# Opening of the kernel: first norm's squares split over Scalar and Vector and summed by TensorE, first weight splits interleaved, late constant loads issued later

A Trainium2 kernel in raw Bass, reviewed for correctness before it was run.

## The reference

~~~python
import math
import jax
import jax.numpy as jnp
from jax import lax
import numpy as np
D_MODEL = 1024
BATCH = 1
SEQ = 2048
DEPTH = 1
DEC_BATCH = 8
DEC_SEQ = 4
PAST_LEN = 16384
PAGE_SIZE = 128
D_MIX = D_MODEL
CONV_CH = D_MIX // 2
CONV_WIDTH = 31
CONV_GROUPS = 4
MLSTM_HEADS = 4
MLSTM_WIDTH = D_MIX - CONV_CH
MLSTM_HEAD_DIM = MLSTM_WIDTH // MLSTM_HEADS
MLSTM_CHUNK = 64
D_FF = ((8 * D_MODEL // 3 + 127) // 128) * 128
FFN_CONV_WIDTH = 3
PLE_DIM = 256
EPS = 1e-6
OFF_Q = 2 * CONV_CH
OFF_K = OFF_Q + MLSTM_WIDTH
OFF_V = OFF_K + MLSTM_WIDTH
OFF_O = OFF_V + MLSTM_WIDTH
OFF_I = OFF_O + MLSTM_WIDTH
OFF_F = OFF_I + MLSTM_HEADS
IN_COLS = OFF_F + MLSTM_HEADS
kernel_name = "hymba_conformer_mlstm_convffn_step"
def rmsnorm(x, g):
    xf = x.astype(jnp.float32)
    y = xf * lax.rsqrt(jnp.mean(xf * xf, axis=-1, keepdims=True) + EPS)
    return (y * g.astype(jnp.float32)).astype(x.dtype)
def group_layernorm(x, g, b, groups):
    shp = x.shape
    xf = x.astype(jnp.float32).reshape(*shp[:-1], groups, shp[-1] // groups)
    mu = jnp.mean(xf, axis=-1, keepdims=True)
    var = jnp.mean(jnp.square(xf - mu), axis=-1, keepdims=True)
    y = ((xf - mu) * lax.rsqrt(var + EPS)).reshape(shp)
    return (y * g.astype(jnp.float32) + b.astype(jnp.float32)).astype(x.dtype)
def causal_dwconv(u, buf, w, b):
    width = w.shape[0]
    u_ext = jnp.concatenate([buf.astype(u.dtype), u], axis=1)
    y = lax.conv_general_dilated(
        u_ext, w[:, None, :].astype(u.dtype), window_strides=(1,), padding="VALID",
        dimension_numbers=("NWC", "WIO", "NWC"), feature_group_count=u.shape[-1])
    new_buf = u_ext[:, u_ext.shape[1] - (width - 1):]
    return y + b.astype(u.dtype), new_buf
def mlstm_chunkwise(q, k, v, i_pre, f_pre, C0, n0, m0):
    B, S, H, DH = q.shape
    L = math.gcd(S, MLSTM_CHUNK)
    NC = S // L
    def to_chunks(a):
        return jnp.swapaxes(a.reshape(B, NC, L, *a.shape[2:]), 0, 1)
    log_f = jax.nn.log_sigmoid(f_pre)
    causal = jnp.tril(jnp.ones((L, L), dtype=bool))
    def step(carry, inp):
        C, n, m = carry
        qc, kc, vc, ic, lfc = inp
        bcum = jnp.swapaxes(jnp.cumsum(lfc, axis=1), 1, 2)
        ih = jnp.swapaxes(ic, 1, 2)
        d = bcum[:, :, :, None] - bcum[:, :, None, :] + ih[:, :, None, :]
        d = jnp.where(causal, d, -jnp.inf)
        inter = bcum + m[:, :, None]
        m_t = jnp.maximum(inter, jnp.max(d, axis=-1))
        w_intra = jnp.exp(d - m_t[..., None])
        w_inter = jnp.exp(inter - m_t)
        s = jnp.einsum("blhd,bshd->bhls", qc, kc) * w_intra
        num = (jnp.einsum("bhls,bshe->bhle", s, vc)
               + jnp.einsum("blhd,bhde->bhle", qc, C) * w_inter[..., None])
        den = jnp.sum(s, axis=-1) + jnp.einsum("blhd,bhd->bhl", qc, n) * w_inter
        h = num / jnp.maximum(jnp.abs(den), jnp.exp(-m_t))[..., None]
        b_last = bcum[:, :, -1]
        g = b_last[..., None] - bcum + ih
        m_new = jnp.maximum(b_last + m, jnp.max(g, axis=-1))
        decay = jnp.exp(b_last + m - m_new)
        ws = jnp.exp(g - m_new[..., None])
        C_new = decay[..., None, None] * C + jnp.einsum("bhs,bshd,bshe->bhde", ws, kc, vc)
        n_new = decay[..., None] * n + jnp.einsum("bhs,bshd->bhd", ws, kc)
        return (C_new, n_new, m_new), jnp.swapaxes(h, 1, 2)
    (C1, n1, m1), hs = lax.scan(
        step, (C0, n0, m0),
        (to_chunks(q), to_chunks(k), to_chunks(v), to_chunks(i_pre), to_chunks(log_f)))
    h = jnp.swapaxes(hs, 0, 1).reshape(B, S, H, DH)
    return h, C1, n1, m1
def trunk_layer(x, p, conv_buf, C0, n0, m0, ffn_buf,
                g_mix_pre, w_in, b_igate, b_fgate, w_conv_mix, b_conv_mix, g_conv_norm,
                b_conv_norm, g_mlstm_norm, w_out, g_mix_post, g_ffn_pre, w_up, w_conv_ffn,
                b_conv_ffn, w_down, g_ffn_post, g_ple, w_ple, w_ple_gate):
    B, S, _ = x.shape
    f32 = jnp.float32
    h = rmsnorm(x, g_mix_pre)
    z = h @ w_in
    a = z[..., :CONV_CH] * jax.nn.sigmoid(z[..., CONV_CH:OFF_Q])
    a, conv_buf_new = causal_dwconv(a, conv_buf, w_conv_mix, b_conv_mix)
    a = jax.nn.silu(group_layernorm(a, g_conv_norm, b_conv_norm, CONV_GROUPS))
    def heads(t):
        return t.reshape(B, S, MLSTM_HEADS, MLSTM_HEAD_DIM).astype(f32)
    q = heads(z[..., OFF_Q:OFF_K]) * (MLSTM_HEAD_DIM ** -0.5)
    k = heads(z[..., OFF_K:OFF_V])
    v = heads(z[..., OFF_V:OFF_O])
    i_pre = z[..., OFF_I:OFF_F].astype(f32) + b_igate.astype(f32)
    f_pre = z[..., OFF_F:IN_COLS].astype(f32) + b_fgate.astype(f32)
    hm, C1, n1, m1 = mlstm_chunkwise(q, k, v, i_pre, f_pre,
                                     C0.astype(f32), n0.astype(f32), m0.astype(f32))
    mu = jnp.mean(hm, axis=-1, keepdims=True)
    var = jnp.mean(jnp.square(hm - mu), axis=-1, keepdims=True)
    hm = ((hm - mu) * lax.rsqrt(var + EPS)).reshape(B, S, MLSTM_WIDTH) * g_mlstm_norm.astype(f32)
    hm = (hm * jax.nn.sigmoid(z[..., OFF_O:OFF_I].astype(f32))).astype(x.dtype)
    mix = jnp.concatenate([a, hm], axis=-1) @ w_out
    x = x + rmsnorm(mix, g_mix_post)
    up = rmsnorm(x, g_ffn_pre) @ w_up
    up, ffn_buf_new = causal_dwconv(up, ffn_buf, w_conv_ffn, b_conv_ffn)
    f = jax.nn.gelu(up[..., :D_FF], approximate=True) * up[..., D_FF:]
    x = x + rmsnorm(f @ w_down, g_ffn_post)
    x = x + (p @ w_ple) * jax.nn.sigmoid(rmsnorm(x, g_ple) @ w_ple_gate)
    return (x, conv_buf_new, C1.astype(C0.dtype), n1.astype(n0.dtype), m1.astype(m0.dtype),
            ffn_buf_new)
def setup_inputs(seed: int = 0) -> dict:
    key = jax.random.key(seed)
    ks = jax.random.split(key, 32)
    nrm = jax.random.normal
    f32 = jnp.float32
    def gain(kk, n):
        return 1.0 + 0.05 * nrm(kk, (DEPTH, n), f32)
    return {
        "x_prompt": nrm(ks[0], (BATCH, SEQ, D_MODEL), f32),
        "x_sample": nrm(ks[1], (DEC_BATCH, DEC_SEQ, D_MODEL), f32),
        "p_prompt": nrm(ks[2], (DEPTH, BATCH, SEQ, PLE_DIM), f32),
        "p_sample": nrm(ks[3], (DEPTH, DEC_BATCH, DEC_SEQ, PLE_DIM), f32),
        "state_conv_mix": 0.5 * nrm(ks[4], (DEPTH, DEC_BATCH, CONV_WIDTH - 1, CONV_CH), f32),
        "state_mlstm_C": 0.3 * nrm(ks[5], (DEPTH, DEC_BATCH, MLSTM_HEADS, MLSTM_HEAD_DIM, MLSTM_HEAD_DIM), f32),
        "state_mlstm_n": 0.5 * jnp.abs(nrm(ks[6], (DEPTH, DEC_BATCH, MLSTM_HEADS, MLSTM_HEAD_DIM), f32)),
        "state_mlstm_m": nrm(ks[7], (DEPTH, DEC_BATCH, MLSTM_HEADS), f32),
        "state_conv_ffn": nrm(ks[8], (DEPTH, DEC_BATCH, FFN_CONV_WIDTH - 1, 2 * D_FF), f32),
        "g_mix_pre": gain(ks[9], D_MODEL),
        "w_in": nrm(ks[10], (DEPTH, D_MODEL, IN_COLS), f32) * D_MODEL ** -0.5,
        "b_igate": 0.1 * nrm(ks[11], (DEPTH, MLSTM_HEADS), f32),
        "b_fgate": 3.0 + 0.5 * nrm(ks[12], (DEPTH, MLSTM_HEADS), f32),
        "w_conv_mix": nrm(ks[13], (DEPTH, CONV_WIDTH, CONV_CH), f32) * CONV_WIDTH ** -0.5,
        "b_conv_mix": 0.02 * nrm(ks[14], (DEPTH, CONV_CH), f32),
        "g_conv_norm": gain(ks[15], CONV_CH),
        "b_conv_norm": 0.02 * nrm(ks[16], (DEPTH, CONV_CH), f32),
        "g_mlstm_norm": gain(ks[17], MLSTM_WIDTH),
        "w_out": nrm(ks[18], (DEPTH, D_MIX, D_MODEL), f32) * D_MIX ** -0.5,
        "g_mix_post": gain(ks[19], D_MODEL),
        "g_ffn_pre": gain(ks[20], D_MODEL),
        "w_up": nrm(ks[21], (DEPTH, D_MODEL, 2 * D_FF), f32) * D_MODEL ** -0.5,
        "w_conv_ffn": nrm(ks[22], (DEPTH, FFN_CONV_WIDTH, 2 * D_FF), f32) * FFN_CONV_WIDTH ** -0.5,
        "b_conv_ffn": 0.02 * nrm(ks[23], (DEPTH, 2 * D_FF), f32),
        "w_down": nrm(ks[24], (DEPTH, D_FF, D_MODEL), f32) * D_FF ** -0.5,
        "g_ffn_post": gain(ks[25], D_MODEL),
        "g_ple": gain(ks[26], D_MODEL),
        "w_ple": nrm(ks[27], (DEPTH, PLE_DIM, D_MODEL), f32) * PLE_DIM ** -0.5,
        "w_ple_gate": nrm(ks[28], (DEPTH, D_MODEL, D_MODEL), f32) * D_MODEL ** -0.5,
    }
def reference(x_prompt, x_sample, p_prompt, p_sample, state_conv_mix, state_mlstm_C,
              state_mlstm_n, state_mlstm_m, state_conv_ffn,
              g_mix_pre, w_in, b_igate, b_fgate, w_conv_mix, b_conv_mix, g_conv_norm,
              b_conv_norm, g_mlstm_norm, w_out, g_mix_post, g_ffn_pre, w_up, w_conv_ffn,
              b_conv_ffn, w_down, g_ffn_post, g_ple, w_ple, w_ple_gate):
    bp = x_prompt.shape[0]
    st_dtype = state_mlstm_C.dtype
    zc = jnp.zeros((bp, CONV_WIDTH - 1, CONV_CH), x_prompt.dtype)
    zC = jnp.zeros((bp, MLSTM_HEADS, MLSTM_HEAD_DIM, MLSTM_HEAD_DIM), st_dtype)
    zn = jnp.zeros((bp, MLSTM_HEADS, MLSTM_HEAD_DIM), st_dtype)
    zm = jnp.zeros((bp, MLSTM_HEADS), st_dtype)
    zf = jnp.zeros((bp, FFN_CONV_WIDTH - 1, 2 * D_FF), x_prompt.dtype)
    xp, xs = x_prompt, x_sample
    pc, pC, pn, pm, pf = [], [], [], [], []
    sc, sC, sn, sm, sf = [], [], [], [], []
    for l in range(DEPTH):
        params = (g_mix_pre[l], w_in[l], b_igate[l], b_fgate[l], w_conv_mix[l], b_conv_mix[l],
                  g_conv_norm[l], b_conv_norm[l], g_mlstm_norm[l], w_out[l], g_mix_post[l],
                  g_ffn_pre[l], w_up[l], w_conv_ffn[l], b_conv_ffn[l], w_down[l], g_ffn_post[l],
                  g_ple[l], w_ple[l], w_ple_gate[l])
        xp, c1, C1, n1, m1, f1 = trunk_layer(xp, p_prompt[l], zc, zC, zn, zm, zf, *params)
        pc.append(c1); pC.append(C1); pn.append(n1); pm.append(m1); pf.append(f1)
        xs, c2, C2, n2, m2, f2 = trunk_layer(
            xs, p_sample[l], state_conv_mix[l], state_mlstm_C[l], state_mlstm_n[l],
            state_mlstm_m[l], state_conv_ffn[l], *params)
        sc.append(c2); sC.append(C2); sn.append(n2); sm.append(m2); sf.append(f2)
    conv_mix_prompt = jnp.stack(pc)
    mlstm_C_prompt = jnp.stack(pC)
    mlstm_n_prompt = jnp.stack(pn)
    mlstm_m_prompt = jnp.stack(pm)
    conv_ffn_prompt = jnp.stack(pf)
    conv_mix_sample = jnp.stack(sc)
    mlstm_C_sample = jnp.stack(sC)
    mlstm_n_sample = jnp.stack(sn)
    mlstm_m_sample = jnp.stack(sm)
    conv_ffn_sample = jnp.stack(sf)
    return (xp, xs, conv_mix_prompt, mlstm_C_prompt, mlstm_n_prompt, mlstm_m_prompt,
            conv_ffn_prompt, conv_mix_sample, mlstm_C_sample, mlstm_n_sample, mlstm_m_sample,
            conv_ffn_sample)
_drawn_inputs = setup_inputs
def setup_inputs(seed=0):
    import zlib
    import numpy as np
    out = dict(_drawn_inputs(seed))
    spreads = {}
    factors = {'b_conv_mix': 2.679, 'b_conv_norm': 4.698, 'b_conv_ffn': 3.649, 'g_ple': 23.189}
    for name, (base, spread) in spreads.items():
        noise = np.random.default_rng([zlib.crc32(name.encode()), seed]).standard_normal(out[name].shape)
        drawn = base * np.exp(spread * noise) if base else spread * noise
        out[name] = jnp.asarray(drawn.astype(out[name].dtype))
    for name, factor in factors.items():
        out[name] = (out[name] * factor).astype(out[name].dtype)
    return out
~~~

## The kernel before

This version passed the check below.

Parts that the change does not touch are left out, as marked.

~~~python
from contextlib import ExitStack
import numpy as np
import concourse.bass as bass
from concourse import mybir
ALU = mybir.AluOpType
ACT = mybir.ActivationFunctionType
F32 = mybir.dt.float32
F32R = mybir.dt.float32r
BF16 = mybir.dt.bfloat16
P = 128
D = 1024
KD = D // P
SEQ, DEC_B, DEC_S = 2048, 8, 4
SAMP = DEC_B * DEC_S
TOK = SEQ + SAMP
NBLK = 5
T = TOK // NBLK
TP = T - SAMP
NCH = 4
GATES = 36
LC = T // NCH
LL = TP // NCH
CW = 31
CT = 4
H = 4
DF = 2816
FT = DF // P
FH = FT // 2
PLE = 2
EPS = 1e-6
E1 = P + 1
GROUPS = 108
UNITS = 108
FRONT = 12
EARLY = 8
LATE = FRONT - EARLY
G_OUT, G_EARLY = 24, 32
TAIL = 2
RAW = 2
RING = 3
FIN = [("ple", i) for i in range(KD)] + [("gate", i) for i in range(KD)]
# ... lines 42 to 54 left out
AT = {last: Places(last) for last in (False, True)}
# ... lines 56 to 78 left out
USED_UP = {last: used_up(last) for last in (False, True)}
# ... lines 80 to 95 left out
UNIT_ENDS = {last: unit_ends(last) for last in (False, True)}
PARTS = len(UNIT_ENDS[False][1])
SPLITS = UNITS
W_EARLY, W_LATE, W_FIN = 86, 94, 98
SPLIT_UNITS = [u for u in range(FRONT + UNITS)
               if not G_EARLY <= u < G_EARLY + EARLY and not AT[False].u_next <= u < AT[False].u_fin]
SPLIT_NTH = {u: r for r, u in enumerate(SPLIT_UNITS)}
assert len(SPLIT_UNITS) == SPLITS
SPLIT_ON_VECTOR = [SPLIT_NTH[u + RING] for first in (AT[False].u_dna, AT[False].u_dnb) for u in range(first, first + FH)
# ... lines 105 to 123 left out
def stores_before(u):
    return sum(split_at(r) % RING == u % RING and split_at(r) < u for r in range(SPLITS))
def stores_until(row):
    u = row - W_EARLY
    return u % RING, sum(v % RING == u % RING for v in range(u + 1))
VEC = {}
# ... lines 130 to 135 left out
NVEC = _at
MIX = [("g", 12), ("g", 13), ("rows", 0), ("g", 14), ("A", 0), ("g", 15), ("B", 0), ("g", 16), ("C", 0),
# ... lines 138 to 140 left out
MIX_MID = MIX[:MIX.index(("half", 0))] + [
    ("root", 1), ("early", 0), ("B", 3), ("C", 3), ("early", 1), ("root", 2), ("T2", 1), ("half", 0), ("half", 1),
    ("more", 0), ("T2", 2), ("more", 1)]
MIX_FIRST = [("g", 12), ("g", 13), ("rows", 0), ("g", 14), ("A", 0), ("g", 15), ("B", 0), ("g", 16), ("C", 0),
# ... lines 145 to 148 left out
TURNS_FIRST = {18: {2: ("T1", 0), 6: ("T1", 1)}, 20: {5: ("T1", 2), 6: ("T1", 3)},
               22: {3: ("T2", 0), 6: ("T2", 1)}, 23: {2: ("T2", 2), 5: ("T2", 3)}}
MIX_LAST = [step for step in MIX if step != ("T2", 0)]
MIX_LAST.insert(MIX_LAST.index(("A", 2)) + 1, ("T2", 0))
TURNS, TURNS_LAST = {"T1": 17, "T2": 20}, {"T1": 17, "T2": 21}
BEGUN = (1, 2)
TAPS = ([(0, k) for k in range(8)] + [(0, 8)] + [tap for n in range(22) for tap in ((0, 9 + n), (1, 1 + n))]
        + [tap for n in range(4) for tap in ((1, 23 + 2 * n), (3, n), (1, 24 + 2 * n), (2, n + 1))]
        + [tap for k in range(5, CW) for tap in ((2, k), (3, k - 1))] + [(3, CW - 1)])
TAPS_FRONT = (0, 8, 22, 36, 52)
TURN_ENDS = (52, 86, 91, 99, 106, 111, 122)
BANK_END = {0: CW - 1, 1: CW - 1, 2: 16, 3: CW - 1}
assert len(TAPS) == TURN_ENDS[-1] == CT * CW - len(BEGUN) and TAPS.index((2, BANK_END[2])) < TURN_ENDS[2] + 4
BATCHES = ((0, 1, 2, 3), (4, 5, 6), (7,))
Y_PIECES = ((0, 4), (4, 6), (6, 7), (7, 8))
PIECES = (0, 32, 64)
MASK_ROWS = ((4, 0, 28), (36, 28, 28), (68, 56, 60), (0, 116, 4), (32, 120, 4), (64, 124, 4))
class Signal:
    def __init__(self, sem, per, ring=0, unit=1):
        self.sem, self.per, self.ring, self.unit = sem, per, ring, unit
    def done(self, blk, k):
        return blk * (self.per * self.unit) + (self.ring + k) * self.unit
    def free(self, blk, j):
        return blk * (self.per * self.unit) + (j + 1) * self.unit
def hymba_layer(nc, t):
    ctx = ExitStack()
    with ctx:
        def sb(name, shape, dt=F32):
            return ctx.enter_context(nc.sbuf_tensor(name, shape, dt))
        def signal(name, per, ring=0, unit=1):
            return Signal(ctx.enter_context(nc.semaphore(name)), per, ring, unit)
        with nc.sbuf_tensor("f_split", [P, FH, 2, T], F32R) as f:
# ... lines 181 to 209 left out
        out = out_room[:, :].rearrange("p (k t) -> p k t", k=KD)
        v1 = out_room[:, 0:5 * E1].rearrange("p (c e) -> p c e", e=E1)
        k_tok = out_room[:, 5 * E1:5 * E1 + 5 * P].rearrange("p (c e) -> p c e", e=P)
        q_dec = out_room[:, 5 * (E1 + P):5 * (E1 + P) + DEC_B * (SAMP + DEC_S)]
        mixf = out_room[:, 4 * T:8 * T].rearrange("p (c t) -> p c t", c=4)
        conv_tok = f_room[:, 16 * T:16 * T + CT * 4 * P].rearrange("p (c n e) -> p c n e", c=CT, e=P)
        w_raw_room = w_raw[:, :, :].rearrange("p r e -> p (r e)")
        wv_dec_a = w_raw_room[:, DEC_B * E1:(DEC_B + 6) * E1].rearrange("p (b e) -> p b e", e=E1)
        k_dec = w_raw_room[0:SAMP, (DEC_B + 6) * E1:(DEC_B + 6) * E1 + P]
        a_in_dec = w_raw_room[0:SAMP, (DEC_B + 6) * E1 + P:(DEC_B + 6) * E1 + P + SAMP]
        wv_dec_b = mix_room[:, 1680 + DEC_B * E1:1680 + (DEC_B + 2) * E1].rearrange("p (b e) -> p b e", e=E1)
        sq = temp_room[:, 0:4 * T].rearrange("p (r t) -> p r t", r=4)
        hf = temp_room[:, 4 * T:8 * T].rearrange("p (r t) -> p r t", r=4)
        h_tok = temp_room[:, 0:H * 5 * E1].rearrange("p (h c e) -> p h c e", h=H, e=E1)
        wexp = temp_room[:, H * 5 * E1:H * 5 * E1 + T]
        ext = temp_room[:, 0:4 * 434].rearrange("p (r s t) -> p r s t", r=2, s=2)
        wv = mix_room[:, 0:4 * E1].rearrange("p (c e) -> p c e", e=E1)
        c_st = mix_room[:, 516:516 + 4 * E1].rearrange("p (c e) -> p c e", e=E1)
        inter = mix_room[:, 1032:1032 + 5 * E1].rearrange("p (c e) -> p c e", e=E1)
        c_homes = (mix_room[:, 1680:1680 + DEC_B * E1], rows[:, 0:4, :].rearrange("p r t -> p (r t)")[:, 0:DEC_B * E1],
                   w_raw_room[:, 0:DEC_B * E1], f_room[:, 16 * T:16 * T + DEC_B * E1])
        c_dec = [home.rearrange("p (b e) -> p b e", e=E1) for home in c_homes]
        gelu_out = mix_room[:, 0:3 * 434].rearrange("p (r t) -> p r t", r=3)
        ple_t = out
        p_last = h[:, 0:PLE]
# ... lines 235 to 246 left out
        sq_next = (mix_room[:, 4 * T:5 * T], mix_room[:, 6 * T:7 * T], f_room[:, 21 * T:22 * T])
        def x_next(i, mid=False):
            return x_next_a[:, i, :] if i < 4 else x_next_w[:, i - 4, :] if mid else x_next_b[:, i - 4, :]
        row_i, row_f, row_t, row_b, row_u = (rows[0:H, n, :] for n in range(5))
# ... lines 251 to 272 left out
        proj = [ctx.enter_context(nc.psum_tensor(f"proj{i}", [P, 512], F32)) for i in range(2)]
        m0, m1, m2, m3, m4, m5 = (ctx.enter_context(nc.psum_tensor(f"m{i}", [P, 512], F32)) for i in range(6))
# ... lines 275 to 284 left out
        s_raw = [[signal(f"s_raw{i}_{part}", UNITS // RAW, unit=16) for part in range(2)] for i in range(RAW)]
        raw_parts = (slice(0, KD * P // 2), slice(KD * P // 2, KD * P))
        s_hi = signal("s_hi", UNITS)
        s_w = [signal(f"s_w{i}", UNITS // RING, unit=16) for i in range(RING)]
        s_kept = [signal(f"s_kept{i}", 0, unit=16) for i in range(RING)]
        s_x = signal("s_x", 1, unit=16)
        s_xna = signal("s_xna", 1, unit=16)
        s_xnb = signal("s_xnb", 1, unit=16)
        s_p = signal("s_p", 1, unit=16)
        s_yout = signal("s_yout", 1, ring=1, unit=32)
        s_proj = signal("s_proj", GROUPS)
        s_evac = signal("s_evac", GROUPS, ring=2)
        s_sq = signal("s_sq", 40)
        s_squse = signal("s_squse", 40, ring=4)
        s_total = signal("s_total", 5)
        s_std = signal("s_std", 5)
        s_rstd = signal("s_rstd", 5)
        s_rb = signal("s_rb", 5)
        s_hf = signal("s_hf", 24)
        s_hhi = signal("s_hhi", 32)
        s_h = signal("s_h", 32)
        s_hread = signal("s_hread", 2 * (KD - 1))
        s_xres = signal("s_xres", 16)
        s_begun = signal("s_begun", 0)
        s_vtok = signal("s_vtok", 0)
# ... lines 310 to 372 left out
        w_kept = nc.dram_tensor("w_kept", [UNITS, P, 2 * KD * P], F32, kind="Internal").ap()
# ... lines 374 to 377 left out
        def _(sp):
            homes = {"vecs": vecs[:, :], "ident": ident[:, :]}
            late_homes = {"reset": reset[:, :, :], "w_gates": out_room[:, 2 * T:2 * T + KD * P], "b_gates": b_gates, "m_dec0": m_dec0}
            sp.dma_start(x_next_a, t["x"][0, :, 0:4]).then_inc(s_xna.sem, 16)
            sp.dma_start(x_next_b, t["x"][0, :, 4:8]).then_inc(s_xnb.sem, 16)
            for name, home in homes.items():
                sp.dma_start(home, t["consts"][name]).then_inc(s_const.sem, 16)
            def split_done(r):
                u = split_at(r)
                sp.wait_ge(s_w[u % RING].sem, s_w[u % RING].done(0, u // RING + 1))
            def load_raw(r):
                for part, cols in enumerate(raw_parts):
                    if r >= RAW:
                        u = split_at(r - RAW)
                        sp.wait_ge(s_w[u % RING].sem, s_w[u % RING].done(0, u // RING + 1) - (0 if part else 8))
                    sp.dma_start(w_raw[:, r % RAW, cols], t["w_units"][source_of(split_at(r), False)][:, cols]).then_inc(
                        s_raw[r % RAW][part].sem, 16)
            def keep(r):
                split_done(r)
                u = split_at(r)
                sp.dma_start(w_kept[source_of(u, False)], w[:, u % RING, :, :].bitcast(F32).rearrange("p s e -> p (s e)")).then_inc(
                    s_kept[u % RING].sem, 16)
            def kept(u):
                sp.wait_ge(s_kept[u % RING].sem, 16 * stores_before(u))
            def used(blk, last, u):
                back = UNITS if u < FRONT else 0
                ends, parts, _ = UNIT_ENDS[last and not back]
                if u + back in parts:
                    sp.wait_ge(s_part.sem, s_part.done(blk, parts[u] + 1))
                else:
                    sp.wait_ge(s_proj.sem, s_proj.done(blk, ends[u + back][0] - back + 1))
            def load_split(blk, last, u, mid=False):
                used(blk, last, u - RING)
                sp.dma_start(w[:, u % RING, :, :].bitcast(F32).rearrange("p s e -> p (s e)"), w_kept[source_of(u, last, mid)]).then_inc(
                    s_w[u % RING].sem, 16)
            for r in range(RAW):
                load_raw(r)
            for name, home in late_homes.items():
                sp.dma_start(home, t["consts"][name]).then_inc(s_late.sem, 16)
            for at, row, n in MASK_ROWS:
                sp.dma_start(out_room[at:at + n, 0:2 * T], t["consts"]["mask"][row:row + n]).then_inc(s_late.sem, 16)
                sp.dma_start(ident_room[at:at + n, :], t["consts"]["ident"][row:row + n]).then_inc(s_late.sem, 16)
            for at in PIECES:
                sp.dma_start(sel_room[at:at + H, :, :], t["consts"]["sel"]).then_inc(s_late.sem, 16)
            def load_kept(u):
                kept(u)
                slot, stores = stores_until(source_of(u, False))
                sp.wait_ge(s_kept[slot].sem, 16 * stores)
                load_split(0, False, u)
            def ready_behind(r):
                return range(split_at(r - RAW) + 1, split_at(r - RAW + 1)) if r < SPLITS else ()
            for r in range(RAW, SPLITS):
                ready = ready_behind(r)
                for u in ready[:1]:
                    load_kept(u)
                if not ready and not ready_behind(r + 1):
                    load_raw(r)
                keep(r - RAW)
                for u in ready[1:2]:
                    load_kept(u)
                if ready:
                    load_raw(r - 1)
                for u in ready[2:]:
                    load_kept(u)
                if ready:
                    load_raw(r)
            def load_next(blk, u):
                sp.wait_ge(s_proj.sem, s_proj.done(blk, UNIT_ENDS[False][0][UNITS + u - RING][0] + 1))
                sp.dma_start(w[:, u % RING, :, :].bitcast(F32).rearrange("p s e -> p (s e)"), w_kept[source_of(u, False, True)]).then_inc(
                    s_w[u % RING].sem, 16)
            keep(SPLITS - 2)
            for u in range(FRONT, FRONT + RING):
                kept(UNITS + u)
                load_next(0, u)
                if u == FRONT:
                    keep(SPLITS - 1)
            with sp.Fori(1, NBLK - 1) as blk:
                for u in range(FRONT + RING, FRONT + UNITS):
                    load_split(blk, False, u, mid=True)
# ... lines 457 to 459 left out
            def final(dst, src):
                sp.dma_start(dst, src).then_inc(s_end.sem, 16)
            for u in range(FRONT + RING, UNITS):
                load_split(last_blk, True, u)
                if u == 2 * FRONT - 4:
                    sp.wait_ge(s_gluuse.sem, s_gluuse.done(last_blk - 1, 8))
                    final(t["conv_mix_p"], a_ext[:, :, TP:TP + CW - 1])
                    final(t["conv_mix_s"], a_dec[:, :, :, DEC_S:])
                elif u == at_last.g_upa + 6:
                    sp.wait_ge(s_cst.sem, s_cst.done(last_blk, H))
                    final(t["c_p"], c_carry[:, :, :])
                    sp.wait_ge(s_row.sem, s_row.done(last_blk, 1))
                    final(t["m_out"], m_row[:, 1:T + 1])
                elif u == at_last.u_fin:
                    sp.wait_ge(s_fconv.sem, s_fconv.done(last_blk, FT))
                    final(t["up_p"], up_tail[:, :, :, :])
                    final(t["up_s"], up_dec[:, :, :, :, :])
            for first, end in Y_PIECES:
                sp.wait_ge(s_fin.sem, s_fin.done(last_blk, end))
                final(t["y"][last_blk, :, first:end], x[:, first:end, :])
            sp.wait_ge(s_end.sem, 16 * (6 + len(Y_PIECES)))
            sp.wait_ge(s_yout.sem, s_yout.done(last_blk - 1, 1))
            for i in range(H):
                sp.wait_ge(s_cout[i].sem, 16)
        @block.gpsimd
        def _(pool):
            def low_part(n, r):
                slot = split_at(r) % RING
                for part, cols in enumerate(raw_parts):
                    pool.wait_ge(s_hi.sem, 2 * n + part + 1)
                    nc.gpsimd.tensor_tensor(w[:, slot, 1, cols], w_raw[:, r % RAW, cols], w[:, slot, 0, cols].bitcast(F32),
                                            ALU.subtract).then_inc(s_w[slot].sem, 8)
# ... lines 492 to 495 left out
        def _(pe):
# ... lines 497 to 499 left out
            def split_product(dst, w_hi, w_lo, a_hi, a_lo, first, last):
                mm(dst, w_hi, a_hi, start=first, stop=False)
                mm(dst, w_hi, a_lo, start=False, stop=False)
                return mm(dst, w_lo, a_hi, start=False, stop=last)
            def group(blk, last, g, act, ready=None, part=None, then=None, bank=None):
                    blocks = blocks_of(g, last)
                    if (part is None or part[0] == 0) and not (last and g in extra) and bank is None:
                        pe.wait_ge(s_evac.sem, s_evac.free(blk, g - 2 if last and g - 2 in extra else g))
                    seen = None if part is None or part[0] == 0 else blocks[part[0] - 1][0]
                    for n in range(*(part or (0, len(blocks)))):
# ... lines 510 to 524 left out
                        if then and n in then:
                            then[n]()
            def warm(bank, count):
                for _ in range(count):
                    mm(bank[:, 0:T], sel_b[:, 0, :], mask_b[:, 0, :], start=True, stop=True)
            def norm_total(blk, n, sums=m4):
                pe.wait_ge(s_squse.sem, s_squse.done(blk, 8 * n + 8))
                for c in range(NCH):
                    ins = mm(sums[0:LC, c:c + 1], sq_sum[:, c * LC:(c + 1) * LC], ones[:, 0:1], start=(c == 0),
                             stop=True, skip_group_check=True)
                ins.then_inc(s_total.sem, 1)
            def norm_total_last(blk, n):
                for sem, at, src in ((s_squse, 8 * n + KD - 1, sq_sum), (s_sq, 8 * n + KD, sq[:, (KD - 1) % 4, :])):
                    pe.wait_ge(sem.sem, sem.done(blk, at))
                    for c in range(NCH):
                        ins = mm(m4[0:LC, c:c + 1], src[:, c * LC:(c + 1) * LC], ones[:, 0:1],
                                 start=(sem is s_squse and c == 0), stop=True, skip_group_check=True)
                ins.then_inc(s_total.sem, 1)
            def next_total(blk):
                pe.wait_ge(s_mixf.sem, s_mixf.done(blk, CT))
# ... lines 545 to 551 left out
            def gates(then=None):
                    for k in range(KD):
                        ins = split_product(m0[0:GATES, 0:T], wg[:, 0, k, :], wg[:, 1, k, :], h[:, k, 0, :], h[:, k, 1, :],
                                            k == 0, k == KD - 1)
                        if k == KD - 1:
                            ins.then_inc(s_gates.sem, 1)
                        if then and k in then:
                            then[k]()
            def two_groups(blk, last, g, act, ready):
                for n in range(KD):
                    group(blk, last, g, act, ready, (n, n + 1))
                    group(blk, last, g + 1, act, None, (n, n + 1))
            for _ in range(8):
                mm(m0[:, 0:T], stack[:, 0:P], stack[:, :], start=True, stop=True)
            norm_total(0, 0, sums=m5)
            norm_spread(0, 0, bank=m2)
            for _ in range(5):
                mm(m0[:, 0:T], stack[:, 0:P], stack[:, :], start=True, stop=True)
            two_groups(0, False, 0, h, lambda n: pe.wait_ge(s_h.sem, s_h.done(0, n + 1)))
            for i in range(FRONT):
                if i > 1:
                    group(0, False, i, h)
                if i == EARLY - 1:
                    pe.wait_ge(s_ready.sem, 3 + len(PIECES))
                    gates()
            def program(blk, last, mid=False):
                L = LL if last else LC
                first = not last and not mid
                def wait_h(m):
                    return lambda n: pe.wait_ge(s_h.sem, s_h.done(blk, 8 * m + n + 1))
# ... lines 582 to 649 left out
                def head_b(i):
# ... lines 651 to 654 left out
                    if i == 0:
                        pe.wait_ge(s_decx.sem, s_decx.done(blk, 1))
                        mm(m3[:, 400:448].rearrange("p (h c) -> p h c", h=H), ones[0:H, 0:1].to_broadcast((H, P)), decay_x,
                           start=True, stop=True)
                    mm(m3[:, 0:E1], k_tok[0:L, 3, :], wv[0:L, 3, :], start=True, stop=True).then_inc(s_kv.sem, 1)
                def head_c(i):
                    q = qkv[:, i % 2, 0, :]
# ... lines 662 to 813 left out
                    elif i == 2 and last:
                        group(blk, last, at.g_fin + n, f, then={2: total_of(n_ple), 5: spread_of(n_ple)})
                    elif i > 1:
                        group(blk, last, at.g_fin + n, f)
            for blk in range(NBLK):
                program(blk, blk == NBLK - 1, 0 < blk < NBLK - 1)
        @block.scalar
        def _(act):
            fn = nc.scalar.activation
            act.sem_inc(s_evac.sem, s_evac.ring)
            act.sem_inc(s_yout.sem, s_yout.unit)
            act.wait_ge(s_setup.sem, SETUP)
            def high_part(u):
                r = SPLIT_NTH[u]
                for part, cols in enumerate(raw_parts):
                    act.wait_ge(s_raw[r % RAW][part].sem, 16 * (r // RAW + 1))
                    if u >= RING and part == 0:
                        act.wait_ge(s_kept[u % RING].sem, 16 * stores_before(u))
                    fn(w[:, u % RING, 0, cols], w_raw[:, r % RAW, cols], ACT.Copy).then_inc(s_hi.sem, 1)
            def split_next(blk, split, g):
                if not split:
                    return
                for u in USED_UP[False][g]:
                    if u in (AT[False].u_dna, AT[False].u_dnb):
                        continue
                    if u + RING in SPLIT_NTH:
                        high_part(u + RING)
            def projected(blk, g):
                act.wait_ge(s_proj.sem, s_proj.done(blk, g + 1))
                return proj[g % 2][:, 0:T]
            def square(blk, n, i, src):
                act.wait_ge(s_squse.sem, s_squse.free(blk, 8 * n + i))
                fn(sq[:, i % 4, :], src, ACT.Square).then_inc(s_sq.sem, 1)
            def root(blk, n, sums=m4, total=None):
                act.wait_ge(s_total.sem, s_total.done(blk, total))
                fn(std[0:LC, :], sums[0:LC, 0:NCH], ACT.Sqrt, bias=eps[0:LC, :], scale=1.0 / D).then_inc(s_std.sem, 1)
            def high_h(blk, nth, m, i, dst, src):
                if nth is not None:
                    act.wait_ge(s_hf.sem, s_hf.done(blk, 8 * nth + i + 1))
                fn(dst[:, i, 0, :], src, ACT.Copy).then_inc(s_hhi.sem, 1)
            def front_group(blk, nth, i, split):
                g = i if not nth else early_at(i, 0 < blk) if i < EARLY else AT[False].g_next + i - EARLY
                src, c = projected(blk, g), i // 2
                if i < EARLY:
                    if i % 2 == 0:
                        act.wait_ge(s_gluuse.sem, s_gluuse.free(blk, 4 * nth + c))
                        fn(glu_v[:, c % 2, :], src, ACT.Copy).then_inc(s_evac.sem, 1)
                    else:
# ... lines 862 to 864 left out
                split_next(blk, split, g)
            def gate_rows(blk, nth):
                steps = nth * s_astep.per
                act.wait_ge(s_gates.sem, s_gates.done(blk, nth + 1))
                fn(row_i, m0[0:H, 0:T], ACT.Identity, bias=b_gates[0:H, :])
                fn(row_f, m0[32:32 + H, 0:T], ACT.Identity, bias=b_gates[32:32 + H, :]).then_inc(s_astep.sem, 1)
                act.wait_ge(s_astep.sem, s_astep.done(blk, steps + 1))
                fn(row_t, row_f, ACT.Abs).then_inc(s_astep.sem, 1)
                act.wait_ge(s_astep.sem, s_astep.done(blk, steps + 2))
                fn(row_t, row_t, ACT.Exp, scale=-1.0).then_inc(s_astep.sem, 1)
                act.wait_ge(s_astep.sem, s_astep.done(blk, steps + 3))
                fn(row_t, row_t, ACT.Ln, bias=1.0).then_inc(s_rowin.sem, 1)
            fn(small[:, 319:320], eps, ACT.Sqrt)
            act.wait_ge(s_xna.sem, s_xna.done(0, 1))
            for i in range(KD):
                if i == 4:
                    act.wait_ge(s_xnb.sem, s_xnb.done(0, 1))
                square(0, 0, i, x_next(i))
            high_part(0)
            root(0, 0, m5, 1)
            high_part(1)
            for i in range(KD):
                high_h(0, 0, 0, i, h, x_next(i))
            for u in range(2, RING):
                high_part(u)
            for name, home in state_homes:
                act.dma_start(home, t[name]).then_inc(s_states.sem, 16)
            act.wait_ge(s_late.sem, 16 * n_late)
            fn(wg[:, 0, :, :], w_gates[:, :, 0:GATES], ACT.Copy).then_inc(s_gate_hi.sem, 1)
            def begin_tap(c):
                act.wait_ge(s_gluuse.sem, s_gluuse.done(0, c + 1))
                wt, bias = VEC["w_conv_mix"] + c * CW, VEC["b_conv_mix"] + c
                fn((m1, m3, m4, m5)[c][:, 0:T], a_ext[:, c, 0:T], ACT.Identity, bias=vecs[:, bias:bias + 1],
                   scale=vecs[:, wt:wt + 1]).then_inc(s_begun.sem, 1)
            for i in range(EARLY):
                front_group(0, 0, i, True)
                if i % 2 and i // 2 in BEGUN:
                    begin_tap(i // 2)
            gate_rows(0, 0)
            for i in range(EARLY, FRONT):
                front_group(0, 0, i, True)
            act.wait_ge(s_states.sem, 16 * len(state_homes))
            def program(blk, last, split=False):
                L = LL if last else LC
# ... lines 909 to 920 left out
                def columns():
# ... lines 922 to 928 left out
                    if last:
                        fn(decay_row[:, 4:12], stack[32:32 + H, TP + DEC_S - 1:T:DEC_S], ACT.Exp)
                    fn(decay_row[:, 0:4], stack[32:32 + H, L - 1:NCH * L:L], ACT.Exp).then_inc(s_col.sem, 1)
                def conv_tokens(tiles):
                    for c in tiles:
# ... lines 934 to 937 left out
                def batch_root(batch):
                    n = len(BATCHES[batch]) * (NCH + (1 if batch and last else 0))
                    act.wait_ge(s_lnvar.sem, s_lnvar.done(blk, batch + 1))
                    fn(ln_std[0:LC, 0:n], ln_mv[0:LC, 0:n, 1], ACT.Sqrt, bias=eps[0:LC, :]).then_inc(s_lnstd.sem, 1)
                def shifted(batch, tiles):
                    act.wait_ge(s_lnshift.sem, (2 if last else 0) + batch + 1)
# ... lines 944 to 986 left out
                def head_c(i):
# ... lines 988 to 992 left out
                    if i == H - 1 and split:
                        act.dma_start(x_next_b, t["x"][blk + 1, :, 4:8]).then_inc(s_xnb.sem, 16)
                    if last:
                        if i == 1:
# ... lines 997 to 1002 left out
                def next_squares(tiles):
                    for k in tiles:
                        if k == 0:
                            act.wait_ge(s_xna.sem, s_xna.done(blk, 2))
                        elif k == 4:
                            act.wait_ge(s_xnb.sem, s_xnb.done(blk, 2))
                        act.wait_ge(s_squse.sem, s_squse.free(blk, 8 * n_next + k + 1))
                        fn(sq_next[k % 3], x_next(k, True), ACT.Square).then_inc(s_sq.sem, 1)
                def next_high(tiles):
                    for k in tiles:
# ... lines 1013 to 1017 left out
                for what, i in MIX_MID if mid else MIX_FIRST if split else MIX_LAST:
# ... lines 1019 to 1029 left out
                    elif what == "rows":
# ... lines 1031 to 1037 left out
                        if mid:
                            act.dma_start(x_next_w, t["x"][blk + 1, :, 4:8]).then_inc(s_xnb.sem, 16)
                    elif what == "T1":
                        conv_tokens((2 * i, 2 * i + 1) if split else range(CT))
# ... lines 1042 to 1305 left out
        def _(dve):
# ... lines 1307 to 1325 left out
            def program(blk, last, next_last=False, first=False, opening=False):
                L = LL if last else LC
# ... lines 1328 to 1365 left out
                def scaled(m, gain, i):
                    if i >= 4:
                        dve.wait_ge(s_h.sem, s_h.done(blk, 8 * m + i - 3))
                    v.scalar_tensor_tensor(hf[:, i % 4, :], x[:, i, :], col(gain, i), m3[:, 0:T], ALU.mult,
                                           ALU.mult).then_inc(s_hf.sem, 1)
                def normalise_first(n, m, gain, count):
                    dve.wait_ge(s_rb.sem, s_rb.done(blk, n + 1))
                    for i in range(count):
                        scaled(m, gain, i)
                def normalise_rest(m, gain, dst, count):
                    for i in range(KD):
                        low_h(m, i, dst, hf[:, i % 4, :])
                        if i + count < KD:
                            scaled(m, gain, i + count)
                def normalise_next(m, tiles):
                    for i in tiles:
                        v.scalar_tensor_tensor(x_next(i, mid), x_next(i, mid), col("g_mix_pre", i),
                                               (m5 if mid else m2)[:, 0:T], ALU.mult, ALU.mult).then_inc(s_hf.sem, 1)
                    if not mid:
                        low_next(m, tiles)
                def low_next(m, tiles):
                    for i in tiles:
                        low_h(m, i, h, x_next(i, mid))
# ... lines 1389 to 1404 left out
                def add_residual_last(n, gain, n_after, m, low_gain, dst):
# ... lines 1406 to 1415 left out
                    for i in range(1, KD + 2):
# ... lines 1417 to 1420 left out
                        if i >= 2:
# ... lines 1422 to 1425 left out
                            sum_squares(n_after, [i - 2])
                def glu(c, lst, nth):
                    if c == 0:
                        n = mark(v.tensor_copy(a_ext[:, :, 0:CW - 1], a_ext[:, :, T:T + CW - 1]))
                        after(n)
                    dve.wait_ge(s_evac.sem, s_evac.done(blk, early_at(2 * c + 1, mid) + 1 if nth else 2 * c + 2))
                    a, s = glu_v[:, c % 2, :], glu_s[:, c % 2, :]
                    if lst:
# ... lines 1434 to 1437 left out
                    else:
                        v.tensor_tensor(a_ext[:, c, CW - 1:], a, s, ALU.mult).then_inc(s_gluuse.sem, 1)
                def conv(pair, lst, nth, marks, taps):
                    n = TP if lst else T
                    for k in taps:
                        for c in (2 * pair, 2 * pair + 1):
                            acc, wt = cv[:, c, :], col("w_conv_mix", c * CW + k)
                            if k == 0:
                                dve.wait_ge(s_gluuse.sem, s_gluuse.done(blk, 4 * nth + c + 1))
                            else:
                                after(marks[-1 if k == CW - 1 and c % 2 else -2])
# ... lines 1449 to 1465 left out
                def tap_first(c, k, last_of):
# ... lines 1467 to 1485 left out
                    else:
                        last_of[c] = mark(ins)
                def conv_first(last_of, part):
                    for c, k in TAPS[TURN_ENDS[part]:TURN_ENDS[part + 1]]:
                        tap_first(c, k, last_of)
                def make_rows(lst, nth):
                    L = LL if lst else LC
                    home_b, home_u = (m5[0:H, 0:T], m2[0:H, 0:T]) if front else (row_b, row_u)
                    dve.wait_ge(s_rowin.sem, s_rowin.done(blk, nth + 1))
                    n1 = mark(v.scalar_tensor_tensor(row_f, row_f, 0.0, row_t, ALU.min, ALU.subtract))
                    after(mark(v.tensor_copy(m_row[:, 0:1], m_row[:, T:T + 1])))
# ... lines 1497 to 1520 left out
                                    ALU.add).then_inc(s_row.sem, 1)
                def row_pieces(lst):
                    piece_of = [mask_b[at:at + H, int(lst), :] for at in PIECES]
                    middle = row_b.bitcast(BF16)[:, 0:T]
                    home_u, home_t = (m2[0:H, 0:T], m5[0:H, 0:T]) if front else (row_u, row_t)
                    dve.wait_ge(s_row.sem, s_row.done(0 if first else blk + 1, 1))
                    link(v.tensor_copy(piece_of[0], home_u))
                    link(v.tensor_tensor(home_t, home_u, piece_of[0], ALU.subtract))
                    link(v.tensor_copy(middle, home_t))
                    v.tensor_copy(piece_of[1], middle)
                    v.tensor_tensor(piece_of[2], home_t, middle, ALU.subtract).then_inc(s_pieces.sem, 1)
                if first:
                    sum_squares(0, range(KD))
                    inverse_root(0)
                    for part, cols in enumerate(raw_parts):
                        dve.wait_ge(s_hi.sem, part + 1)
                        v.tensor_tensor(w[:, 0, 1, cols], w_raw[:, 0, cols], w[:, 0, 0, cols].bitcast(F32),
                                        ALU.subtract).then_inc(s_w[0].sem, 8)
                    dve.wait_ge(s_rb.sem, s_rb.done(blk, 1))
                    for i in range(KD + 4):
                        if i < KD:
                            v.scalar_tensor_tensor(x_next(i), x_next(i), col("g_mix_pre", i), m2[:, 0:T], ALU.mult,
                                                   ALU.mult).then_inc(s_hf.sem, 1)
                        if i >= 4:
                            low_next(0, [i - 4])
                    late_setup()
                    last_of = {}
                    for c in range(CT):
                        glu(c, False, 0)
                        for tap in TAPS[TAPS_FRONT[c]:TAPS_FRONT[c + 1]]:
                            tap_first(*tap, last_of)
                    make_rows(False, 0)
                    row_pieces(False)
                    conv_first(last_of, 0)
                    dve.wait_ge(s_states.sem, 16 * len(state_homes))
                    assert step[0] == STEPS_FIRST, f"STEPS_FIRST = {step[0]}"
                    return
# ... lines 1558 to 1694 left out
                last_of = {c: 0 for c in range(CT)}
                def taps(part):
                    if opening:
                        conv_first(last_of, part)
# ... lines 1699 to 1998 left out
SETUP = 9
STEPS_FIRST = 93
STEPS_OPENING = 32
STEPS_DVE = 310
STEPS_ACT = 3
def kernel(**inputs):
# ... lines 2005 to 2079 left out
    for name, arr in arrays.items():
        arr = np.ascontiguousarray(arr)
        sent[f"in_{name}"] = arr
        ap = nc.dram_tensor(f"in_{name}", arr.shape, mybir.dt.from_np(arr.dtype), kind="ExternalInput").ap()
# ... lines 2084 to 2087 left out
    for name, shape in outs.items():
        t[name] = nc.dram_tensor(f"out_{name}", shape, F32, kind="ExternalOutput").ap()
# ... lines 2090 to 2105 left out
~~~

## The change

The change shortens the start of the kernel, before the first projection. Six of the eight squares of the first RMS norm stay on Scalar and two move to Vector. TensorE sums all eight tiles directly in PSUM, so the chain of Vector additions disappears. The first weight splits are cut into halves and placed in the waits of the norm chain, and the late constants load after the third raw weight unit.

~~~diff
--- before.py
+++ after.py
@@ -158,8 +158,9 @@
 TAPS_FRONT = (0, 8, 22, 36, 52)
 TURN_ENDS = (52, 86, 91, 99, 106, 111, 122)
 BANK_END = {0: CW - 1, 1: CW - 1, 2: 16, 3: CW - 1}
 assert len(TAPS) == TURN_ENDS[-1] == CT * CW - len(BEGUN) and TAPS.index((2, BANK_END[2])) < TURN_ENDS[2] + 4
+BY_SCALAR, BY_VECTOR = (0, 1, 2, 3, 4, 5), (6, 7)
 BATCHES = ((0, 1, 2, 3), (4, 5, 6), (7,))
 Y_PIECES = ((0, 4), (4, 6), (6, 7), (7, 8))
 PIECES = (0, 32, 64)
 MASK_ROWS = ((4, 0, 28), (36, 28, 28), (68, 56, 60), (0, 116, 4), (32, 120, 4), (64, 124, 4))
@@ -218,8 +219,9 @@
         k_dec = w_raw_room[0:SAMP, (DEC_B + 6) * E1:(DEC_B + 6) * E1 + P]
         a_in_dec = w_raw_room[0:SAMP, (DEC_B + 6) * E1 + P:(DEC_B + 6) * E1 + P + SAMP]
         wv_dec_b = mix_room[:, 1680 + DEC_B * E1:1680 + (DEC_B + 2) * E1].rearrange("p (b e) -> p b e", e=E1)
         sq = temp_room[:, 0:4 * T].rearrange("p (r t) -> p r t", r=4)
+        sq_first = temp_room[:, 0:8 * T].rearrange("p (r t) -> p r t", r=8)
         hf = temp_room[:, 4 * T:8 * T].rearrange("p (r t) -> p r t", r=4)
         h_tok = temp_room[:, 0:H * 5 * E1].rearrange("p (h c e) -> p h c e", h=H, e=E1)
         wexp = temp_room[:, H * 5 * E1:H * 5 * E1 + T]
         ext = temp_room[:, 0:4 * 434].rearrange("p (r s t) -> p r s t", r=2, s=2)
@@ -293,8 +295,9 @@
         s_p = signal("s_p", 1, unit=16)
         s_yout = signal("s_yout", 1, ring=1, unit=32)
         s_proj = signal("s_proj", GROUPS)
         s_evac = signal("s_evac", GROUPS, ring=2)
+        s_sqv = signal("s_sqv", 0)
         s_sq = signal("s_sq", 40)
         s_squse = signal("s_squse", 40, ring=4)
         s_total = signal("s_total", 5)
         s_std = signal("s_std", 5)
@@ -411,15 +414,16 @@
                 sp.dma_start(w[:, u % RING, :, :].bitcast(F32).rearrange("p s e -> p (s e)"), w_kept[source_of(u, last, mid)]).then_inc(
                     s_w[u % RING].sem, 16)
             for r in range(RAW):
                 load_raw(r)
-            for name, home in late_homes.items():
-                sp.dma_start(home, t["consts"][name]).then_inc(s_late.sem, 16)
-            for at, row, n in MASK_ROWS:
-                sp.dma_start(out_room[at:at + n, 0:2 * T], t["consts"]["mask"][row:row + n]).then_inc(s_late.sem, 16)
-                sp.dma_start(ident_room[at:at + n, :], t["consts"]["ident"][row:row + n]).then_inc(s_late.sem, 16)
-            for at in PIECES:
-                sp.dma_start(sel_room[at:at + H, :, :], t["consts"]["sel"]).then_inc(s_late.sem, 16)
+            def late_loads():
+                for name, home in late_homes.items():
+                    sp.dma_start(home, t["consts"][name]).then_inc(s_late.sem, 16)
+                for at, row, n in MASK_ROWS:
+                    sp.dma_start(out_room[at:at + n, 0:2 * T], t["consts"]["mask"][row:row + n]).then_inc(s_late.sem, 16)
+                    sp.dma_start(ident_room[at:at + n, :], t["consts"]["ident"][row:row + n]).then_inc(s_late.sem, 16)
+                for at in PIECES:
+                    sp.dma_start(sel_room[at:at + H, :, :], t["consts"]["sel"]).then_inc(s_late.sem, 16)
             def load_kept(u):
                 kept(u)
                 slot, stores = stores_until(source_of(u, False))
                 sp.wait_ge(s_kept[slot].sem, 16 * stores)
@@ -440,8 +444,10 @@
                 for u in ready[2:]:
                     load_kept(u)
                 if ready:
                     load_raw(r)
+                if r == RAW:
+                    late_loads()
             def load_next(blk, u):
                 sp.wait_ge(s_proj.sem, s_proj.done(blk, UNIT_ENDS[False][0][UNITS + u - RING][0] + 1))
                 sp.dma_start(w[:, u % RING, :, :].bitcast(F32).rearrange("p s e -> p (s e)"), w_kept[source_of(u, False, True)]).then_inc(
                     s_w[u % RING].sem, 16)
@@ -560,14 +566,26 @@
             def two_groups(blk, last, g, act, ready):
                 for n in range(KD):
                     group(blk, last, g, act, ready, (n, n + 1))
                     group(blk, last, g + 1, act, None, (n, n + 1))
-            for _ in range(8):
-                mm(m0[:, 0:T], stack[:, 0:P], stack[:, :], start=True, stop=True)
-            norm_total(0, 0, sums=m5)
+            def keep_busy(count):
+                for _ in range(count):
+                    mm(m0[:, 0:T], stack[:, 0:P], stack[:, :], start=True, stop=True)
+            def norm_total_first():
+                for nth, i in enumerate(BY_SCALAR + BY_VECTOR):
+                    if i in BY_SCALAR:
+                        pe.wait_ge(s_sq.sem, s_sq.done(0, nth + 1))
+                    else:
+                        pe.wait_ge(s_sqv.sem, nth - len(BY_SCALAR) + 1)
+                    for c in range(NCH):
+                        ins = mm(m5[0:LC, c:c + 1], sq_first[:, i, c * LC:(c + 1) * LC], ones[:, 0:1],
+                                 start=(nth == 0 and c == 0), stop=True, skip_group_check=True)
+                ins.then_inc(s_total.sem, 1)
+            keep_busy(3)
+            norm_total_first()
+            keep_busy(2)
             norm_spread(0, 0, bank=m2)
-            for _ in range(5):
-                mm(m0[:, 0:T], stack[:, 0:P], stack[:, :], start=True, stop=True)
+            keep_busy(3)
             two_groups(0, False, 0, h, lambda n: pe.wait_ge(s_h.sem, s_h.done(0, n + 1)))
             for i in range(FRONT):
                 if i > 1:
                     group(0, False, i, h)
@@ -822,11 +840,12 @@
             fn = nc.scalar.activation
             act.sem_inc(s_evac.sem, s_evac.ring)
             act.sem_inc(s_yout.sem, s_yout.unit)
             act.wait_ge(s_setup.sem, SETUP)
-            def high_part(u):
+            def high_part(u, parts=(0, 1)):
                 r = SPLIT_NTH[u]
-                for part, cols in enumerate(raw_parts):
+                for part in parts:
+                    cols = raw_parts[part]
                     act.wait_ge(s_raw[r % RAW][part].sem, 16 * (r // RAW + 1))
                     if u >= RING and part == 0:
                         act.wait_ge(s_kept[u % RING].sem, 16 * stores_before(u))
                     fn(w[:, u % RING, 0, cols], w_raw[:, r % RAW, cols], ACT.Copy).then_inc(s_hi.sem, 1)
@@ -875,19 +894,21 @@
                 act.wait_ge(s_astep.sem, s_astep.done(blk, steps + 3))
                 fn(row_t, row_t, ACT.Ln, bias=1.0).then_inc(s_rowin.sem, 1)
             fn(small[:, 319:320], eps, ACT.Sqrt)
             act.wait_ge(s_xna.sem, s_xna.done(0, 1))
-            for i in range(KD):
+            for i in BY_SCALAR:
                 if i == 4:
                     act.wait_ge(s_xnb.sem, s_xnb.done(0, 1))
-                square(0, 0, i, x_next(i))
-            high_part(0)
+                fn(sq_first[:, i, :], x_next(i), ACT.Square).then_inc(s_sq.sem, 1)
+            act.sem_inc(s_sq.sem, len(BY_VECTOR))
+            high_part(0, (0,))
             root(0, 0, m5, 1)
+            high_part(0, (1,))
             high_part(1)
             for i in range(KD):
                 high_h(0, 0, 0, i, h, x_next(i))
-            for u in range(2, RING):
-                high_part(u)
+                if i in (3, 5):
+                    high_part(2, ((i - 3) // 2,))
             for name, home in state_homes:
                 act.dma_start(home, t[name]).then_inc(s_states.sem, 16)
             act.wait_ge(s_late.sem, 16 * n_late)
             fn(wg[:, 0, :, :], w_gates[:, :, 0:GATES], ACT.Copy).then_inc(s_gate_hi.sem, 1)
@@ -1529,21 +1550,25 @@
                     link(v.tensor_copy(middle, home_t))
                     v.tensor_copy(piece_of[1], middle)
                     v.tensor_tensor(piece_of[2], home_t, middle, ALU.subtract).then_inc(s_pieces.sem, 1)
                 if first:
-                    sum_squares(0, range(KD))
-                    inverse_root(0)
+                    dve.wait_ge(s_xnb.sem, s_xnb.done(0, 1))
+                    for i in BY_VECTOR:
+                        v.tensor_tensor(sq_first[:, i, :], x_next(i), x_next(i), ALU.mult).then_inc(s_sqv.sem, 1)
                     for part, cols in enumerate(raw_parts):
                         dve.wait_ge(s_hi.sem, part + 1)
                         v.tensor_tensor(w[:, 0, 1, cols], w_raw[:, 0, cols], w[:, 0, 0, cols].bitcast(F32),
                                         ALU.subtract).then_inc(s_w[0].sem, 8)
+                        if part == 0:
+                            inverse_root(0)
+                    dve.sem_inc(s_squse.sem, KD)
                     dve.wait_ge(s_rb.sem, s_rb.done(blk, 1))
-                    for i in range(KD + 4):
+                    for i in range(KD + 2):
                         if i < KD:
                             v.scalar_tensor_tensor(x_next(i), x_next(i), col("g_mix_pre", i), m2[:, 0:T], ALU.mult,
                                                    ALU.mult).then_inc(s_hf.sem, 1)
-                        if i >= 4:
-                            low_next(0, [i - 4])
+                        if i >= 2:
+                            low_next(0, [i - 2])
                     late_setup()
                     last_of = {}
                     for c in range(CT):
                         glu(c, False, 0)
~~~

## The check

The check is the build for the chip, then a run in the instruction-level simulator with its race detector on. The run must end, and the outputs must be finite and agree with the reference within bounds. The ways it can end:

A. it passes
B. a data race: two accesses to the same memory (SBUF, PSUM or DRAM) that nothing orders, a PSUM bank conflict among them
C. a semaphore race: a wait that different increments can meet, or an increment or clear that is not ordered with a wait and can change what the wait sees
D. deadlock or hang: instructions wait on each other for ever, whether the build finds the cycle, the simulator stops, or the run times out
E. NaN or inf turns up in an output or on the way
F. wrong values: finite, but they differ from the reference by more than the check allows
G. a read of memory that was never written or still holds another tile's data, or an access out of bounds
H. the build refuses the kernel: no space, an operand or instruction that the hardware rules do not allow, or a check of the builder such as low-precision accumulation
I. the chip stops the program with an error

## The review, before the run

**Balancing increment on `s_sq` (least trusted).** Scalar issues six squares, each with `.then_inc(s_sq.sem, 1)`, then `act.sem_inc(s_sq.sem, len(BY_VECTOR))`. TensorE waits `s_sq.done(0, nth + 1)`, which is 1 to 6, and reads `sq_first[:, i, ...]`.

In program order the count runs 1..6 and then 8, so each wait names one square. However, a bare semaphore op belongs to the sequencer. The Trainium skill's PSUM page says such an op waits only for earlier instructions to be dispatched, not completed.

If it ran ahead, squares 0 to 3 plus the 2 would give 6. The waits for 5 and 6 would then pass with squares 4 and 5 in flight. No wait on `s_total` or `s_sq` stands between the squares and the `sem_inc`; placing it after `root` would close the gap. If the checker keeps one engine's increments in program order, the code is clean; otherwise this is a semaphore race or a data race on `sq_first`.

**Totals of `s_sq` and `s_squse`.** `s_sq` ends the opening at 6 + 2 = 8, as before. `s_squse` has ring 4, and `dve.sem_inc(s_squse.sem, KD)` brings it to 12, as the sums did. The next norm's squares wait for 9 to 12 for tiles 0 to 3, and tile 4 waits for 13. That `sem_inc` replaces all eight counts, so no wait sees a mixture.

**`sq_first` aliases `sq` and `hf`.** It covers `temp_room[:, 0:8 * T]`, and `hf` already ends at 8T, so it is in bounds. Scalar reuses `sq` only after `root` has waited on `s_total`. Vector writes `hf` only after `inverse_root`, which follows `root`. Both are ordered after TensorE's reads. Vector's tiles 6 and 7 are guarded by `s_sqv` at 1 and 2.

**`x_next` rewritten in place.** Vector waits for `s_xnb` before squaring tiles 6 and 7. Its gain multiply waits on `s_rb`, which follows `s_total` and so the squares, subject to the first point.

**PSUM m5.** `start=(nth == 0 and c == 0)` clears the bits once. Columns 1 to 3 then overwrite, and tiles 1 to 7 accumulate. `norm_total_last` already uses this pattern. `keep_busy` writes only m0, and `s_total` rides on the last matmul.

**Split order and `s_hi`.** Scalar emits unit 0 part 0, the root, unit 0 part 1, unit 1, then unit 2's parts after tiles 3 and 5. `s_hi` counts 1 to 6 in the order that `low_part` and Vector expect.

**Deadlock.**
- Vector's low part 0 needs `s_hi` 1, which Scalar issues before `root`.
- `inverse_root` needs `root`, which waits on the total.
- Low part 1 needs `s_hi` 2, issued after `root`.
- The raw reload of slot 0 needs `s_w[0]` at 8 and 16, both reached before Vector's normalise loop.
- Scalar's waits for 32 on `s_raw[0]` therefore resolve.
- With the lag cut to two, Vector writes `s_hf` i before it needs high part i-2, so neither engine blocks the other.

**Late loads.** `ready_behind(2)` is empty, so SP runs `load_raw(2)`, `keep(0)`, then `late_loads()` once. `keep(0)` waits for `s_w[0]` at 16, which `late_setup` does not feed. Scalar's `s_late` wait comes after unit 2 is split. Even if a constant's staging room overlapped the new squares, `s_w[0]` at 16 follows `inverse_root`, hence TensorE's reads.

**Build.** `STEPS_FIRST` stays 93. The two opening tap ranges hold 86 taps, and with the visible marks of glu, the rows and the pieces there is no room for eight marks inside `sum_squares`. Removing it should leave the count alone. One extra semaphore is the only new resource.

**Numerics.** The same squares are summed in another order, in fp32 PSUM, against the same `ones`.

Everything closes except the Scalar `sem_inc`, which depends on how the checker orders it against the squares in flight.

A 50%, B 14%, C 27%, D 3%, E 1%, F 1%, G 1%, H 3%, I 0%
Forecast: A

## The result

The version failed with a semaphore race.

~~~text
SemaphoreRace: Activation (I-17779) increments semaphore 125:s_sq from 6 to 8 and is not ordered after PE (I-1791)'s wait for it >= 1, which can be met by Activation (I-17772) (incremented it to 1) and also by this update: on hardware the wait may pass after either.
~~~

## The repair

A later version passed the same check. Against the failing version:

~~~diff
--- before.py
+++ after.py
@@ -892,20 +892,20 @@
                 act.wait_ge(s_astep.sem, s_astep.done(blk, steps + 2))
                 fn(row_t, row_t, ACT.Exp, scale=-1.0).then_inc(s_astep.sem, 1)
                 act.wait_ge(s_astep.sem, s_astep.done(blk, steps + 3))
                 fn(row_t, row_t, ACT.Ln, bias=1.0).then_inc(s_rowin.sem, 1)
             fn(small[:, 319:320], eps, ACT.Sqrt)
             act.wait_ge(s_xna.sem, s_xna.done(0, 1))
             for i in BY_SCALAR:
                 if i == 4:
                     act.wait_ge(s_xnb.sem, s_xnb.done(0, 1))
-                fn(sq_first[:, i, :], x_next(i), ACT.Square).then_inc(s_sq.sem, 1)
-            act.sem_inc(s_sq.sem, len(BY_VECTOR))
+                fn(sq_first[:, i, :], x_next(i), ACT.Square).then_inc(
+                    s_sq.sem, 1 if i != BY_SCALAR[-1] else 1 + len(BY_VECTOR))
             high_part(0, (0,))
             root(0, 0, m5, 1)
             high_part(0, (1,))
             high_part(1)
             for i in range(KD):
                 high_h(0, 0, 0, i, h, x_next(i))
                 if i in (3, 5):
                     high_part(2, ((i - 3) // 2,))
             for name, home in state_homes:
~~~

## Why

**The lines at fault.** Scalar issues the six squares of `BY_SCALAR`, each ending in `.then_inc(s_sq.sem, 1)`. The next statement is a bare increment:

`act.sem_inc(s_sq.sem, len(BY_VECTOR))`

It tops `s_sq` up from 6 to 8, because two of the eight squares moved to Vector and no longer count there. Later norms still expect eight counts from this one.

On the other side, `norm_total_first` waits step by step: `pe.wait_ge(s_sq.sem, s_sq.done(0, nth + 1))`. With block 0 and `ring=0` these are waits for 1, 2, 3, 4, 5 and 6. After each one TensorE reads `sq_first[:, i, ...]`.

**How the message arises.** The six squares carry their increments themselves. The increments fire as the squares complete, in the order of Scalar's queue. The `sem_inc` is attached to no square. By the Trainium skill's page on PSUM, such a sequencer operation waits only until earlier instructions are dispatched.

Nothing between the squares and the `sem_inc` makes Scalar wait for the squares or for TensorE. The only wait inside the loop is the one on `s_xnb` before square 4.

So the 2 may be added early. It meets the waits for 1 and 2 with no square finished. In general, a wait for n can pass with only n - 2 squares finished. Even with squares 0 to 3 complete, 4 + 2 = 6 lets the waits for 5 and 6 through while squares 4 and 5 are in flight.

The tool reports the first such wait: TensorE's `>= 1`, which is met by the increment "to 1" and "also by this update", the one "from 6 to 8".

**The repair.** It deletes the bare `sem_inc` and lets the last square carry the balance: `1 if i != BY_SCALAR[-1] else 1 + len(BY_VECTOR)`. The count now runs 1, 2, 3, 4, 5, 8.

Waits 1 to 5 are met by the first five squares. The wait for 6 is met only by the sixth square's completion. The final value is still 8, so the later waits on `s_sq` are unchanged.

This cures the fault rather than hiding it, because every unit of `s_sq` in the opening is now added by the completion of a square. The jump from 5 to 8 is also not ordered after the wait for 1, yet the repaired version passed. The difference is that this jump, made by the last square in Scalar's in-order queue, cannot overtake the five increments before it.

**What is not at fault.** The repair touches only these lines. The eight-tile sum in `m5`, `s_sqv`, the halved weight splits, `late_loads` and the shorter lag in Vector's loop all stay, and the repaired version passed with them. So does the other new bare increment, `dve.sem_inc(s_squse.sem, KD)`. That one follows `inverse_root(0)` and replaces all eight counts instead of adding to counts that are being watched one at a time.

**Not settled.** Whether a data race on `sq_first` would have been reported next is not shown, since the run ended at the semaphore race. Moving the bare increment behind `root`, which waits on `s_total` and hence on TensorE's totals, should also order it. That variant was not run.

## On a chip

Yes, it could do harm: the early 2 can let TensorE sum a tile of `sq_first` before its square has landed, which can give a wrong first norm for block 0 with no error. This rests on the Trainium skill's PSUM page, which says a sequencer increment can fire while earlier engine work is in flight, and on the code; no run on a chip is shown.

## The review in hindsight

The review named the cause and chose another letter. It put `act.sem_inc(s_sq.sem, len(BY_VECTOR))` first and recalled that a sequencer operation waits only for dispatch. It worked out that "squares 0 to 3 plus the 2 would give 6" and found no wait in between.

It then left the decision to an open condition: "If the checker keeps one engine's increments in program order, the code is clean". That gave A 50% and C 27%. The rule it had just cited already denies this order for a bare increment behind engine work.

The code showed the rest before any run. TensorE waits for 1 to 6 separately, and 2 alone satisfies the first two of them. The visible `act.sem_inc(s_evac.sem, s_evac.ring)` is no precedent, since it stands at the head of Scalar's program, before any evacuation.

The remaining checks agree with the repaired version's pass: the aliasing of `sq_first`, the accumulation in m5, the split order, `s_squse`, the late loads and the step count.

## What to carry to other kernels

When work moves between engines and a semaphore is topped up to keep its old total, check whether another engine is waiting on lower values of that semaphore at the time. A bare increment behind engine instructions is not ordered after their completion by program order alone, so it can stand in for increments that have not happened. The repair here put the balance on the last producing instruction; elsewhere, check that this instruction completes after the other producers, which does not hold for DMAs by issue order. For each wait, ask whether any other increment could meet it if it came early.
